# A change to a kernel

A Trainium2 kernel in Tile for eight cores. Each change is traced through the code before it is run; then its result is given, and at the end why.

## The inputs

From the reference program:

~~~python
D_MODEL = 1024
BATCH = 1
SEQ = 2048
DEPTH = 1
GRID_W = 64
CTX_LEN = 256
N_HEADS = 16
N_KV_HEADS = 4
HEAD_DIM = D_MODEL // N_HEADS
Q_GROUP = N_HEADS // N_KV_HEADS
WINDOW = 128
BLOCK = 128
ROPE_THETA = 10000.0
N_POOL_GROUPS = 4
POOL_WINDOWS = (2, 4, 8, 16)
POOL_WIDTH = D_MODEL // 2
POOL_GROUP_DIM = POOL_WIDTH // N_POOL_GROUPS
Q_WIDTH = N_HEADS * HEAD_DIM
KV_WIDTH = N_KV_HEADS * HEAD_DIM
N_BRANCHES = 2
GATE_WIDTH = N_BRANCHES * D_MODEL
IN_WIDTH = Q_WIDTH + 2 * KV_WIDTH + POOL_WIDTH + GATE_WIDTH
D_FF = 4 * D_MODEL
N_MOD = 6
ALPHA = (2.0 * DEPTH) ** 0.25
BETA = (8.0 * DEPTH) ** -0.25
LN_EPS = 1e-6
NEG_INF = -1e30
kernel_name = "hybrid_pool_swa_dit_block"
_first_inputs = setup_float32
_narrow_inputs = setup_float32
~~~

The reference program's inputs, by name, type and shape, before any split over the cores:

~~~text
x: bfloat16 [1, 2048, 1024]
c: bfloat16 [1, 1024]
ctx: bfloat16 [1, 256, 1024]
c_ctx: bfloat16 [1024]
w_ada: bfloat16 [1, 1024, 6144]
b_ada: bfloat16 [1, 6144]
w_in: bfloat16 [1, 1024, 4096]
w_attn_branch: bfloat16 [1, 1024, 1024]
w_pool: bfloat16 [1, 4, 128, 256]
pool_scale: bfloat16 [1, 1024]
attn_sink: bfloat16 [1, 16]
w_out: bfloat16 [1, 1024, 1024]
ln1_g: bfloat16 [1, 1024]
ln1_b: bfloat16 [1, 1024]
w_mlp_in: bfloat16 [1, 1024, 4096]
w_mlp_out: bfloat16 [1, 4096, 1024]
ln2_g: bfloat16 [1, 1024]
ln2_b: bfloat16 [1, 1024]
~~~

## The kernel

This version passes the check below.

~~~python
import math
import ml_dtypes
import numpy as np
import concourse.bass as bass
from concourse import mybir
from concourse.libnrt import PhysicalAddress, get_dma_mask_from_physical, logical_to_physical_core_id
F32 = mybir.dt.float32
BF = mybir.dt.bfloat16
ACT = mybir.ActivationFunctionType
OP = mybir.AluOpType
ET = mybir.EngineType
D = 1024
ALPHA = 2.0 ** 0.25
EPS = 1e-6
NC = 8
ROWS = 256
GROUPS = [list(range(NC))]
def input_shard_spec():
    rows = (None, ("core_a", "core_b", "hbm"), None)
    return {"x": rows, "ctx": rows}
def _tables():
    bf = ml_dtypes.bfloat16
    d = np.arange(128) % 64
    half, dd = d // 32, d % 32
    inv = 1.0 / (10000.0 ** ((dd % 16) / 16.0))
    sign = np.where(dd < 16, -1.0, 1.0)
    cs = np.zeros((NC, 128, 2, ROWS), np.float64)
    for p in range(NC):
        pos = np.arange(ROWS) + p * ROWS
        coord = np.where(half[:, None] == 0, (pos // 64)[None], (pos % 64)[None])
        ang = coord * inv[:, None]
        cs[p, :, 0] = np.cos(ang)
        cs[p, :, 1] = np.sin(ang) * sign[:, None]
    sq = np.zeros((128, 2, 128))
    sq[:, 0] = np.eye(128)
    partner = np.where(dd < 16, np.arange(128) + 16, np.arange(128) - 16)
    sq[partner, 1, np.arange(128)] = 1.0
    j, i = np.arange(128)[:, None], np.arange(128)[None]
    mk = np.zeros((NC, 128, 2, 2, 128))
    mk[:, :, :, 0] = (j >= i)[None, :, None]
    mk[:, :, :, 1] = (j <= i)[None, :, None]
    mk[0, :, 0, 0] = 0.0
    mk[NC - 1, :, 1, 1] = 0.0
    ic = np.zeros((NC, 4, ROWS))
    t = np.arange(2048)
    for g, w in enumerate((2, 4, 8, 16)):
        cnt = np.clip(t + w // 2, 0, 2048) - np.clip(t - w // 2, 0, 2048)
        ic[:, g] = (1.0 / cnt).reshape(NC, ROWS)
    fl = np.ones((NC, 2))
    fl[0, 0] = 0.0
    fl[NC - 1, 1] = 0.0
    one = np.zeros((NC, 2, 128))
    one[4:, 0] = 1.0
    one[4:6, 1] = 1.0
    return dict(
        cs=cs.astype(bf), sq=sq.astype(bf), mk=mk.astype(bf), ic=ic.astype(bf),
        fl=fl.astype(np.float32), one=one.astype(bf),
    )
def kernel(tc, ins, outs):
    nc = tc.nc
    out = outs[0]
    T = {k: nc.inline_tensor(v, name="tbl_" + k) for k, v in _tables().items()}
    x, ctx = ins["x"], ins["ctx"]
    w_ada, w_in = ins["w_ada"][0], ins["w_in"][0]
    w_ab, w_pool, w_out = ins["w_attn_branch"][0], ins["w_pool"][0], ins["w_out"][0]
    w1, w2 = ins["w_mlp_in"][0], ins["w_mlp_out"][0]
    from contextlib import ExitStack
    es = ExitStack()
    with es:
        const = es.enter_context(tc.sbuf_pool(name="const", bufs=1))
        ring = es.enter_context(tc.sbuf_pool(name="ring", bufs=10))
        small = es.enter_context(tc.sbuf_pool(name="small", bufs=4))
        mid = es.enter_context(tc.sbuf_pool(name="mid", bufs=1))
        psum = es.enter_context(tc.psum_pool(name="psum", bufs=4))
        psz = es.enter_context(tc.psum_pool(name="psz", bufs=1))
        def acc(name="acc"):
            return psum.tile([128, 512], F32, name=name, tag="acc")
        pid = nc.sync.partition_id()
        wz = const.tile([128, 256], BF, name="wz")
        nc.vector.memset(wz[:], 0.0)
        x_both = const.tile([128, 2, D], BF, name="x_both")
        x_own = [x_both[:, i, :] for i in range(2)]
        cT = [const.tile([128, 8], BF, name=f"cT{i}") for i in range(2)]
        nc.scalar.dma_start(out=x_both[:], in_=x[0].rearrange("(n p) d -> p n d", p=128))
        nc.scalar.dma_start(out=cT[0][:], in_=ins["c"][0].rearrange("(p j) -> p j", j=8))
        nc.scalar.dma_start(out=cT[1][:], in_=ins["c_ctx"].rearrange("(p j) -> p j", j=8))
        wa_v = w_ada.rearrange("(p j) n -> p j n", j=8)
        wa1 = ring.tile([128, 8, 512], BF, name="wa1", tag="ring")
        nc.sync.dma_start(out=wa1[:, :, 0:256], in_=wa_v[:, :, bass.ds(pid * 256, 256)])
        sq = const.tile([128, 2, 128], BF, name="sq")
        nc.sync.dma_start(out=sq[:], in_=T["sq"][:])
        b_ada = ins["b_ada"]
        bada1 = const.tile([1, 256], BF, name="bada1")
        nc.sync.dma_start(out=bada1[:], in_=b_ada[0:1, bass.ds(pid * 256, 256)])
        one = const.tile([1, 2, 128], BF, name="one")
        nc.sync.dma_start(out=one[:], in_=T["one"][bass.ds(pid, 1)])
        ident = sq[:, 0, :]
        att_cm = tc.sbuf_pool(name="att", bufs=1)
        att = att_cm.__enter__()
        early_cm = tc.sbuf_pool(name="early", bufs=1)
        early = early_cm.__enter__()
        cx = early.tile([32, D], BF, name="cx")
        w_in_v = w_in.rearrange("(k p) n -> p k n", p=128)
        w_k = early.tile([128, 8, 256], BF, name="w_k")
        w_v = [early.tile([128, 4, 256], BF, name=f"w_v{i}") for i in range(2)]
        nc.sync.dma_start(out=w_k[:], in_=w_in_v[:, :, 1024:1280])
        nc.sync.dma_start(out=w_v[0][:], in_=w_in_v[:, 0:4, 1280:1536])
        first = tc.manual_schedule(engines={ET.PE, ET.DVE, ET.Activation})
        first.__enter__()
        ones = const.tile([128, 2], BF, name="ones")
        nc.vector.memset(ones[:], 1.0)
        mhalf = const.tile([128, 1], F32, name="mhalf")
        nc.vector.memset(mhalf[:], -0.5)
        def warm(n):
            for _ in range(n):
                w_ = acc("warm")
                nc.tensor.matmul(w_[:, 0:256], wz[:, 0:128], wz[:], start=True, stop=True)
        th = small.tile([128, 2, 8], F32, name="th", bufs=1)
        nc.scalar.activation(th[:, 0, 0:1], wz[:, 0:1], ACT.Tanh)
        sc = const.tile([128, 8, 2], BF, name="sc")
        thx = small.tile([128, 2, 8], F32, name="thx", bufs=1)
        for i in range(2):
            nc.scalar.activation(th[:, i, :], cT[i][:], ACT.Tanh, scale=0.5)
        m1 = const.tile([128, 2, 2], F32, name="m1")
        g1all = const.tile([128, 8, 4], F32, name="g1all")
        def mod_cols(ps, w, n, ncol, bias, flag):
            for c in range(n):
                o_ = ps[:, c * ncol:c * ncol + ncol]
                cc_ = slice(c * 128, c * 128 + 128)
                nc.tensor.matmul(o_, bias[0:1, cc_], ones[0:1, 0:ncol], start=True, stop=False)
                nc.tensor.matmul(o_, flag, ones[0:1, 0:ncol], start=False, stop=False)
                for j in range(8):
                    nc.tensor.matmul(o_, w[:, j, cc_], sc[:, j, 0:ncol], start=False, stop=(j == 7))
        def mod1_send():
            pm = acc("pm1")
            mod_cols(pm, wa1, 2, 2, bada1, one[0:1, 0, :])
            add = nc.scalar.activation(m1[:].rearrange("p a b -> p (a b)"), pm[:, 0:4], ACT.Copy)
            with tc.collective(replica_groups=GROUPS, shared_outs=[g1all[:]], sems=1) as cc:
                inc = cc.remote_dma_broadcast_einops(g1all[:], m1[:].rearrange("p a b -> p (a b)"), remote_sem=cc.sems[0], repeat="R p f -> S p R f")
                cc.wait_inc(cc.sems[0], inc, acquire=[g1all[:]])
            return add
        def bn(src, n=128):
            st = small.tile([128, 2, 6], F32, name="st")[0:n]
            for h in range(2):
                nc.vector.bn_stats(st[:, h, :], src[:, h * 512:h * 512 + 512])
            return st
        def bn_end(st, n=128):
            mv = small.tile([128, 2], F32, name="mv")[0:n]
            ve = small.tile([128, 1], F32, name="ve")[0:n]
            rs = small.tile([128, 1], F32, name="rs")[0:n]
            nc.vector.bn_aggr(mv, st.rearrange("p a b -> p (a b)"))
            nc.vector.tensor_scalar(ve, mv[:, 1:2], EPS, None, OP.add)
            nc.gpsimd.tensor_tensor(rs, ve, mhalf[0:n], OP.pow)
            return mv, rs
        uO = [early.tile([128, ROWS], BF, name=f"uO{k}") for k in range(8)]
        def normalize(src, st):
            xn = early.tile([128, D], BF, name="xn", bufs=2)
            nc.vector.tensor_scalar(xn[:], src, st[0][:, 0:1], st[1], OP.subtract, OP.mult)
            return xn
        def transposes(xns):
            tps = [psum.tile([128, 4, ROWS], BF, name="tp", tag="acc") for _ in range(2)]
            for i, xn in enumerate(xns):
                for k in range(8):
                    nc.tensor.transpose(tps[k % 2][:, k // 2, i * 128:i * 128 + 128], xn[:, k * 128:k * 128 + 128], ident)
                warm(1 + i)
            return tps
        def modulate(tps, dst):
            for k in range(8):
                cl = slice(k % 2 * 2, k % 2 * 2 + 1)
                s_, b_ = g1all[:, 4 + k // 2, cl], g1all[:, k // 2, cl]
                if k % 2:
                    nc.scalar.activation(dst[k][:], tps[1][:, k // 2, :], ACT.Identity, bias=b_, scale=s_)
                else:
                    nc.vector.tensor_scalar(dst[k][:], tps[0][:, k // 2, :], s_, b_, OP.mult, OP.add)
        warm(27)
        st0 = bn_end(bn(x_own[0]))
        for i in range(2):
            nc.vector.scalar_tensor_tensor(thx[:, i, :], th[:, i, :], 1.0, cT[i][:], OP.add, OP.mult)
        nc.vector.tensor_scalar(sc[:].rearrange("p j c -> p c j"), thx[:], 0.5, None, OP.mult)
        jk = early.tile([128, D], BF, name="jk")
        sm = small.tile([128, 2], F32, name="sm", bufs=1)
        m_2 = small.tile([128, 1], F32, name="m_2", bufs=1)
        mv1 = small.tile([128, 1], F32, name="mv1", bufs=1)
        ve1 = small.tile([128, 1], F32, name="ve1", bufs=1)
        rs1 = small.tile([128, 1], F32, name="rs1", bufs=1)
        nc.scalar.activation(jk[:], x_own[1], ACT.Copy, accum_out=sm[:, 0:1])
        nc.scalar.activation(jk[:], x_own[1], ACT.Square, scale=1.0 / 32.0, accum_out=sm[:, 1:2])
        m1_add = mod1_send()
        nc.vector.tensor_scalar(mv1[:], sm[:, 0:1], 1.0 / D, None, OP.mult)
        nc.vector.tensor_tensor(m_2[:], mv1[:], mv1[:], OP.mult)
        nc.vector.scalar_tensor_tensor(ve1[:], sm[:, 1:2], EPS, m_2[:], OP.add, OP.subtract)
        nc.gpsimd.tensor_tensor(rs1[:], ve1[:], mhalf[:], OP.pow)
        st1 = (mv1[:], rs1[:])
        xn_o = [normalize(x_own[i], st) for i, st in enumerate((st0, st1))]
        def queue_after(inst, prev):
            tc.add_manual_dep(inst.ins, prev.ins.name, mybir.DependencyInfo(mybir.DependencyClass.NoSync, mybir.DependencyReason.DATA), reason="queue order")
            return inst
        first_load, hold = [], [m1_add]
        def load(dst, src):
            d = nc.sync.dma_start(out=dst, in_=src)
            if not first_load:
                tc.add_manual_dep(d.ins, hold[-1].ins.name, mybir.DependencyInfo(mybir.DependencyClass.Sync, mybir.DependencyReason.DATA), reason="after the exchange's source")
                first_load.append(d)
            else:
                queue_after(d, first_load[0])
            return d
        def load_ring(src, name):
            t = ring.tile([128, 8, 512], BF, name=name, tag="ring")
            load(t[:], src)
            return t
        def win(cols):
            return w_in.rearrange("(k p) n -> p k n", p=128)[:, :, cols]
        def load_g(i):
            return load_ring(win(slice(2048 + i * 512, 2560 + i * 512)), f"w_g{i}")
        def regroup(i, raw_q):
            t_ = ring.tile([128, 8, 512], BF, name=f"w_q{i}", tag="ring")
            for k in range(8):
                nc.vector.tensor_copy(t_[:, k, :].rearrange("p (j hh d) -> p hh j d", j=4, hh=2), raw_q[:, k, :].rearrange("p (hh j d) -> p hh j d", hh=2, j=4))
            return t_
        load(w_v[1][:], w_in_v[:, 4:8, 1280:1536])
        load(cx[:], ctx[0])
        w_p = load_ring(win(slice(1536, 2048)), "w_p")
        cs = const.tile([128, 2, ROWS], BF, name="cs")
        load(cs[:], T["cs"][bass.ds(pid, 1)])
        wa2 = load_ring(wa_v[:, :, bass.ds(pid * 512 + 2048, 512)], "wa2")
        bada2 = const.tile([1, 512], BF, name="bada2")
        load(bada2[:], b_ada[0:1, bass.ds(pid * 512 + 2048, 512)])
        w_g = [load_g(0), load_g(1)]
        warm(4)
        tp_o = transposes(xn_o)
        modulate(tp_o, uO)
        slab = [att.tile([128, 552], BF, name=f"slab{i}") for i in range(4)]
        sk = [s_[:, 0:256].rearrange("p (c t) -> p c t", c=2) for s_ in slab]
        sv = [s_[:, 256:520].rearrange("p (h e) -> p h e", h=4) for s_ in slab]
        sp_ = [s_[:, 520:552].rearrange("p (g t) -> p g t", g=4) for s_ in slab]
        vc = att.tile([128, 2, 4, 66], BF, name="vc")
        nc.vector.memset(vc[:, :, :, 64:66], 1.0)
        for i in (1, 2):
            nc.vector.memset(sv[i][:, :, 64:66], 1.0)
        qT = [att.tile([128, 2, 4, 128], BF, name=f"qT{i}") for i in range(2)]
        tg = [mid.tile([128, 4, ROWS], BF, name=f"tg{i}") for i in range(4)]
        NE = 272
        pe = att.tile([128, 4, NE], BF, name="pe")
        kvc = att.tile([128, 4, 32], BF, name="kvc")
        kvall = att.tile([128, 8, 4, 32], BF, name="kvall")
        uC = early.tile([128, 4, 2, 32], BF, name="uC")
        m2 = const.tile([128, 4], F32, name="m2")
        g2all = const.tile([128, 8, 4], F32, name="g2all")
        def proj2(lhs, rhs, name):
            ps = acc(name)
            for c in range(2):
                for k in range(8):
                    nc.tensor.matmul(ps[:, c * 256:c * 256 + 256], lhs(c, k), rhs(k), start=(k == 0), stop=(k == 7))
            return ps
        def v_proj(i):
            ps = acc("pv")
            for k in range(8):
                nc.tensor.matmul(ps[:, 0:256], uO[k][:, i * 128 - 128:i * 128], w_v[k // 4][:, k % 4, :], start=(k == 0), stop=(k == 7))
            nc.scalar.activation(sv[i][:, :, 0:64], ps[:, 0:256].rearrange("p (h d) -> p h d", h=4), ACT.Copy)
        def p_proj(g):
            ps = acc("pp")
            for k in range(8):
                nc.tensor.matmul(ps[:, 0:256], w_p[:, k, g * 128:g * 128 + 128], uO[k][:], start=(k == 0), stop=(k == 7))
            nc.scalar.activation(pe[:, g, 8:264], ps[:, 0:256], ACT.Copy)
        def rope_raw(ps):
            raw = att.tile([128, 512], BF, name="raw", bufs=3)
            nc.scalar.activation(raw[:], ps[:], ACT.Copy)
            return raw
        def rope_perm(raw):
            pp = acc("prm")
            nc.tensor.matmul(pp[:], sq[:, 1, :], raw[:], start=True, stop=True)
            return pp
        def rope_mix(raw, pp, cos, sin, split):
            t2 = att.tile([128, 512], BF, name="t2", bufs=2)
            nc.vector.tensor_tensor(split(raw[:]), split(raw[:]), cos, OP.mult)
            nc.vector.tensor_tensor(split(t2[:]), split(pp[:]), sin, OP.mult)
            return t2
        def gate_pair(i, parts=(0, 1, 2, 3), open_=[]):
            if parts[0] == 0:
                open_.append(acc("pg"))
            ps = open_[-1]
            for part in parts:
                c2, ks = part // 2, range(part % 2 * 4, part % 2 * 4 + 4)
                c = i * 2 + c2
                for k in ks:
                    nc.tensor.matmul(ps[:, c2 * 256:c2 * 256 + 256], w_g[c // 4][:, k, (c % 4) * 128:(c % 4) * 128 + 128], uO[k][:], start=(k == 0), stop=(k == 7))
            if parts[-1] == 3:
                nc.scalar.activation(tg[i // 2][:, i % 2 * 2:i % 2 * 2 + 2, :].rearrange("p c t -> p (c t)"), ps[:], ACT.Tanh, scale=0.5)
        pks = [acc("pk") for _ in range(2)]
        for k in range(8):
            for c in range(2):
                nc.tensor.matmul(pks[c][:, 0:256], w_k[:, k, c * 128:c * 128 + 128], uO[k][:], start=(k == 0), stop=(k == 7))
        raw_ko = att.tile([128, 512], BF, name="raw", bufs=3)
        for c in range(2):
            nc.scalar.activation(raw_ko[:, c * 256:c * 256 + 256], pks[c][:, 0:256], ACT.Copy)
        st_c = bn_end(bn(cx[:], n=32), n=32)
        xn_c = early.tile([32, D], BF, name="xn_c")
        nc.vector.tensor_scalar(xn_c[:], cx[:], st_c[0][:, 0:1], st_c[1], OP.subtract, OP.mult)
        for i in (1, 2):
            v_proj(i)
        tp_c = psum.tile([128, 4, 2, 32], BF, name="tp_c", tag="acc")
        for k in range(8):
            nc.tensor.transpose(tp_c[:, k // 2, k % 2, :], xn_c[:, k * 128:k * 128 + 128], sq[0:32, 0, 0:32])
        pp_ko = rope_perm(raw_ko)
        g1c = g1all[:].rearrange("p r (j c) -> p c r j", c=2)
        tcx = early.tile([128, 4, 2, 32], F32, name="tcx")
        nc.vector.tensor_tensor(tcx[:], tp_c[:], g1c[:, 1, 4:8].unsqueeze(3).to_broadcast([128, 4, 2, 32]), OP.mult)
        nc.vector.tensor_tensor(uC[:], tcx[:], g1c[:, 1, 0:4].unsqueeze(3).to_broadcast([128, 4, 2, 32]), OP.add)
        for g in range(4):
            p_proj(g)
            if g == 1:
                pc_ = acc("pkc")
                for ch in range(4):
                    for k in range(8):
                        nc.tensor.matmul(pc_[:, ch * 32:ch * 32 + 32], (w_k[:, k, :] if ch < 2 else w_v[k // 4][:, k % 4, :])[:, ch % 2 * 128:ch % 2 * 128 + 128], uC[:, k // 2, k % 2, :], start=(k == 0), stop=(k == 7))
                nc.scalar.activation(kvc[:].rearrange("p a b -> p (a b)"), pc_[:, 0:128], ACT.Copy)
        bc = lambda a: a.unsqueeze(1).to_broadcast([128, 2, 256])
        two = lambda v: v.rearrange("p (c t) -> p c t", c=2)
        t2 = rope_mix(raw_ko, pp_ko, bc(cs[:, 0]), bc(cs[:, 1]), two)
        for i in (1, 2):
            ts_ = slice(i * 128 - 128, i * 128)
            nc.vector.tensor_tensor(sk[i], two(raw_ko[:])[:, :, ts_], two(t2[:])[:, :, ts_], OP.add)
        nc.vector.tensor_copy(sp_[1], pe[:, :, 8:16])
        slab_done = nc.vector.tensor_copy(sp_[2], pe[:, :, 256:264])
        del first_load[0]
        hold.append(slab_done)
        w_qr = [load_ring(win(slice(i * 512, i * 512 + 512)), f"w_qr{i}") for i in range(2)]
        mk = const.tile([128, 2, 2, 128], BF, name="mk")
        load(mk[:], T["mk"][bass.ds(pid, 1)])
        sink = const.tile([128, 16], F32, name="sink")
        sinkb = const.tile([128, 16], BF, name="sinkb")
        load(sinkb[:], ins["attn_sink"][0:1, :].to_broadcast([128, 16]))
        pm2 = acc("pm2")
        mod_cols(pm2, wa2, 4, 1, bada2, one[0:1, 1, :])
        nc.vector.tensor_copy(m2[:], pm2[:, 0:4])
        with tc.collective(replica_groups=GROUPS, shared_outs=[kvall[:], g2all[:], slab[0][:], slab[3][:]], sems=3) as cc:
            flat = "p a b -> p (a b)"
            for arm in tc.SwitchCoreId([ET.Pool]):
                r = arm.logical % NC
                phys = [logical_to_physical_core_id(arm.logical - r + i, arm.node_id_4) for i in range(NC)]
                mask = 0xFFFF
                for p in phys:
                    mask &= get_dma_mask_from_physical(p, phys[0])
                inc0 = cc.remote_dma_broadcast_einops(kvall[:].rearrange("p r a b -> p r (a b)"), kvc[:].rearrange(flat), remote_sem=cc.sems[0], repeat="R p f -> S p R f")
                for dst, src, to in ((slab[3], slab[1], (r + NC - 1) % NC), (slab[0], slab[2], (r + 1) % NC)):
                    a_ = PhysicalAddress.from_phys(phys[to])
                    cc.remote_dma(dst[:], src[:], remote_sem=cc.sems[2], pid=a_.pnc, routing_id=arm.pa.rid, dma_engine_mask=mask)
                inc1 = cc.remote_dma_broadcast_einops(g2all[:], m2[:], remote_sem=cc.sems[1], repeat="R p f -> S p R f")
                cc.wait_inc(cc.sems[0], inc0, acquire=[kvall[:]])
                cc.wait_inc(cc.sems[2], 2 * mask.bit_count(), acquire=[slab[0][:], slab[3][:]])
                cc.wait_inc(cc.sems[1], inc1, acquire=[g2all[:]])
        def vc_rows():
            vcp = psum.tile([128, 2, 2, 128], BF, name="vcp", tag="acc")
            for i in range(2):
                for v in range(2):
                    nc.tensor.transpose(vcp[:, i, v, :], kc[:, 2 + v, i * 128:i * 128 + 128], ident)
            nc.vector.tensor_copy(vc[:, :, :, 0:64], vcp[:].rearrange("p i v (b d) -> p i (v b) d", b=2))
        csq = cs[:].unsqueeze(2).to_broadcast([128, 2, 2, 256])
        def q_part(kp, jj, c, open_=[]):
            if c == 0:
                open_.append(acc("pq"))
            ps = open_[-1]
            cq = slice((jj * 2 + c) * 128, (jj * 2 + c) * 128 + 128)
            for k in range(8):
                nc.tensor.matmul(ps[:, c * 256:c * 256 + 256], w_q[kp][:, k, cq], uO[k][:], start=(k == 0), stop=(k == 7))
            if c == 1:
                raws[kp, jj] = rope_raw(ps)
        raws, q_done = {}, []
        def q_fin(kp, jj):
            raw = raws[kp, jj]
            pp = rope_perm(raw)
            jt = lambda v: v.rearrange("p (j t) -> p j t", j=2)
            t2 = rope_mix(raw, pp, csq[:, 0], csq[:, 1], jt)
            s4 = lambda v: v.rearrange("p (j t q) -> p t j q", j=2, t=2)
            q_done.append(nc.vector.tensor_tensor(qT[kp][:, :, jj * 2:jj * 2 + 2, :], s4(raw[:]), s4(t2[:]), OP.add))
        gate_pair(0)
        gate_pair(1)
        kvt = att.tile([128, 4, 8, 32], BF, name="kvt")
        nc.vector.tensor_copy(kvt[:].rearrange("p c r t -> p r c t"), kvall[:])
        kc = kvt[:].rearrange("p c r t -> p c (r t)")
        w_q = [regroup(0, w_qr[0])]
        gate_pair(2)
        vc_rows()
        nc.vector.tensor_scalar(sink[:], sinkb[:], 80.0, None, OP.min)
        nc.scalar.activation(sink[:], sink[:], ACT.Exp)
        w_q.append(regroup(1, w_qr[1]))
        gate_pair(3)
        for jj in range(2):
            for c in range(2):
                q_part(0, jj, c)
        q_part(1, 0, 0)
        q_fin(0, 0)
        q_part(1, 0, 1)
        q_fin(0, 1)
        q_part(1, 1, 0)
        q_part(1, 1, 1)
        first.__exit__(None, None, None)
        second = tc.manual_schedule(engines={ET.PE})
        second.__enter__()
        fl = const.tile([128, 2], F32, name="fl")
        load(fl[:], T["fl"][bass.ds(pid, 1)].to_broadcast([128, 2]))
        ic = const.tile([128, 4, ROWS], BF, name="ic")
        load(ic[:].rearrange("p g t -> p (g t)"), T["ic"][bass.ds(pid, 1)].rearrange("o g t -> o (g t)").to_broadcast([128, 4 * ROWS]))
        w_g.append(load_g(2))
        w_g.append(load_g(3))
        w_pl = const.tile([128, 4, 256], BF, name="w_pl")
        load(w_pl[:], w_pool.rearrange("g c d -> c g d"))
        ps_col = const.tile([128, 8], BF, name="ps_col")
        load(ps_col[:], ins["pool_scale"][0].rearrange("(k p) -> p k", p=128))
        w_abt = [load_ring(w_ab.rearrange("(k p) n -> p k n", p=128)[:, :, i * 512:i * 512 + 512], f"w_ab{i}") for i in range(2)]
        w_ot = [load_ring(w_out.rearrange("(k p) n -> p k n", p=128)[:, :, i * 512:i * 512 + 512], f"w_o{i}") for i in range(2)]
        lnb = {}
        for nm in ("ln1_g", "ln1_b", "ln2_g", "ln2_b"):
            lnb[nm] = const.tile([128, D], BF, name=nm)
            load(lnb[nm][:], ins[nm][0:1, :].to_broadcast([128, D]))
        attnT = [[mid.tile([128, 4, 128], BF, name=f"attnT{t}{h}") for h in range(2)] for t in range(2)]
        ao = [mid.tile([128, 16, 64], BF, name=f"ao{t}") for t in range(2)]
        den = att.tile([128, 2, 16], F32, name="den")
        rec = att.tile([128, 2, 16], F32, name="rec")
        s2 = att.tile([128, 4, NE], BF, name="s2")
        s4 = att.tile([128, 3, NE], BF, name="s4")
        pooled = mid.tile([128, 4, ROWS], BF, name="pooled")
        psf = const.tile([128, 8], F32, name="psf")
        g2bf = const.tile([128, 8, 4], BF, name="g2bf")
        gb = const.tile([128, 2, D], BF, name="gb")
        def pooling():
            queue_after(nc.vector.tensor_scalar(pe[:, :, 0:8], sp_[0], fl[:, 0:1], None, OP.mult), q_done[-1])
            queue_after(nc.vector.tensor_scalar(pe[:, :, 264:272], sp_[3], fl[:, 1:2], None, OP.mult), q_done[-1])
            nc.vector.tensor_tensor(s2[:, :, 0:271], pe[:, :, 0:271], pe[:, :, 1:272], OP.add)
            nc.vector.tensor_tensor(pooled[:, 0, :], s2[:, 0, 7:263], ic[:, 0, :], OP.mult)
            nc.vector.tensor_tensor(s4[:, :, 0:269], s2[:, 1:4, 0:269], s2[:, 1:4, 2:271], OP.add)
            nc.vector.tensor_tensor(pooled[:, 1, :], s4[:, 0, 6:262], ic[:, 1, :], OP.mult)
            nc.vector.tensor_tensor(s2[:, 2:4, 0:265], s4[:, 1:3, 0:265], s4[:, 1:3, 4:269], OP.add)
            nc.vector.tensor_tensor(pooled[:, 2, :], s2[:, 2, 4:260], ic[:, 2, :], OP.mult)
            nc.vector.tensor_tensor(s4[:, 2, 0:257], s2[:, 3, 0:257], s2[:, 3, 8:265], OP.add)
            nc.vector.tensor_tensor(pooled[:, 3, :], s4[:, 2, 0:256], ic[:, 3, :], OP.mult)
            q_done.append(nc.vector.tensor_tensor(pooled[:], pooled[:], pe[:, :, 8:264], OP.subtract))
        def mod2_use(gi):
            if gi == 0:
                queue_after(nc.vector.tensor_copy(g2bf[:], g2all[:]), q_done[-1])
            r0, f = ((0, 0.5 / ALPHA), (6, 1.0 / ALPHA))[gi]
            for h in range(2):
                pb = psz.tile([128, 2, 512], F32, name="pbz", tag="z", bufs=2)[:, 0, :] if gi else acc("pb")[:]
                for c in range(4):
                    nc.tensor.matmul(pb[:, c * 128:c * 128 + 128], g2bf[:, r0 + h, c:c + 1].to_broadcast([128, 128]), ident, start=True, stop=True)
                dst = gb[:, gi, h * 512:h * 512 + 512]
                if gi:
                    nc.scalar.activation(dst, pb, ACT.Copy, scale=f)
                else:
                    q_done.append(queue_after(nc.vector.tensor_scalar(dst, pb, f, None, OP.mult), q_done[-1]))
        def pool_gate(c):
            nc.vector.tensor_scalar(tg[2 + c // 4][:, c % 4, :], tg[2 + c // 4][:, c % 4, :], 1.0, psf[:, c:c + 1], OP.add, OP.mult)
        def pool_out(c2):
            pl = acc("ppl")
            for c1 in range(2):
                c = c2 * 2 + c1
                nc.tensor.matmul(pl[:, c1 * 256:c1 * 256 + 256], w_pl[:, c // 2, (c % 2) * 128:(c % 2) * 128 + 128], pooled[:, c // 2, :], start=True, stop=True)
            d_ = tg[2 + c2 // 2][:, c2 % 2 * 2:c2 % 2 * 2 + 2, :].rearrange("p c t -> p (c t)")
            nc.vector.tensor_tensor(d_, pl[:], d_, OP.mult)
        def psf_cast():
            queue_after(nc.vector.tensor_copy(psf[:], ps_col[:]), q_done[-1])
        def scores(t, kp, kt):
            sps = psz.tile([128, 2, 512], F32, name="sps", tag="z", bufs=2)
            for b in range(2):
                sl = slice(b * 64, b * 64 + 64)
                if kt < 3:
                    kk = sk[t + kt][sl, kp, :]
                else:
                    kk = kc[sl, kp, (kt - 3) * 128:(kt - 3) * 128 + 128]
                nc.tensor.matmul(sps[:, b, :], kk, qT[kp][sl, t].rearrange("p j q -> p (j q)"), start=True, stop=True)
            pt_ = att.tile([128, 2, 512], BF, name="pt_", bufs=8)
            nc.scalar.activation(pt_[:], sps[:], ACT.Exp, scale=0.125)
            if kt in (0, 2):
                mv_ = pt_[:].rearrange("p b (j q) -> p (b j) q", j=4)
                mb = mk[:, t, kt // 2, :].unsqueeze(1).to_broadcast([128, 8, 128])
                eng = nc.vector if t == kp == 1 and kt == 2 else nc.gpsimd
                eng.tensor_tensor(mv_, mv_, mb, OP.mult)
            return pt_
        ao_done = []
        def scale_wo(i, ks, prev=None):
            for k in ks:
                queue_after(nc.vector.tensor_tensor(w_ot[i][:, k, :], w_ot[i][:, k, :], gb[:, 0, i * 512:i * 512 + 512], OP.mult), prev or ao_done[-1])
        def v_of(t, kt, kv, n):
            return sv[t + kt][:, kv, 0:n] if kt < 3 else vc[:, kt - 3, kv, 0:n]
        def weighted(t, kp, b, pts):
            kv = kp * 2 + b
            pa = acc("pa")
            for j in range(4):
                for n, kt in enumerate(KTS):
                    nc.tensor.matmul(pa[:, j * 65:j * 65 + 65], pts[kt][:, b, j * 128:j * 128 + 128], v_of(t, kt, kv, 65), start=(n == 0), stop=(n == 4))
            pav = pa[:, 0:260].rearrange("p (j e) -> p j e", j=4)
            hs = slice(kv * 4, kv * 4 + 4)
            nc.vector.tensor_tensor(den[:, t, hs], pav[:, :, 64], sink[:, hs], OP.add)
            nc.vector.tensor_scalar(ok[:, t, hs], pav[:, :, 64], 1e25, None, OP.is_le)
            nc.vector.scalar_tensor_tensor(okb[:, t, hs], den[:, t, hs], 1e-25, ok[:, t, hs], OP.is_ge, OP.mult)
            nc.vector.reciprocal(rec[:, t, hs], den[:, t, hs])
            ao_done.append(None)
            ao_done[-1] = nc.vector.tensor_tensor(ao[t][:, hs, :], pav[:, :, 0:64], rec[:, t, hs].unsqueeze(2).to_broadcast([128, 4, 64]), OP.mult)
        KTS = (0, 2, 1, 3, 4)
        from functools import partial
        ok = att.tile([128, 2, 16], F32, name="ok")
        okb = att.tile([128, 2, 16], BF, name="okb")
        n_ok = att.tile([1, 1], mybir.dt.int32, name="n_ok")
        def count_ok():
            pc = acc("pc")
            nc.tensor.matmul(pc[0:1, 0:32], ones[:, 0:1], okb[:].rearrange("p t h -> p (t h)"), start=True, stop=True)
            with nc.allow_low_precision(reason="a sum of ones, exact in int32"):
                nc.vector.tensor_reduce(n_ok[:], pc[0:1, 0:32], axis=mybir.AxisListType.X, op=OP.add)
        def q_fins():
            q_fin(1, 0)
            q_fin(1, 1)
            pooling()
        def q_fins():
            q_fin(1, 0)
            q_fin(1, 1)
            pooling()
        gq = [partial(gate_pair, i, (h,)) for i in (4, 5, 6) for h in range(4)]
        pe_fill = [q_fins] + gq[0:6] + [partial(mod2_use, 0)] + gq[6:]
        dve_fill = {(1, 0, 4): (0, range(4)), (1, 1, 0): (0, range(4, 8)), (1, 1, 3): (1, range(4))}
        def next_fill(n=1):
            for _ in range(n):
                if pe_fill:
                    pe_fill.pop(0)()
        prev = None
        for kp in range(2):
            for t in range(2):
                pts = {}
                for n, kt in enumerate(KTS):
                    pts[kt] = scores(t, kp, kt)
                    if n == 1 and prev is not None:
                        weighted(*prev[:2], 0, prev[2])
                    elif n == 2 and prev is not None:
                        weighted(*prev[:2], 1, prev[2])
                    else:
                        next_fill()
                    if (kp, t, n) in dve_fill:
                        scale_wo(*dve_fill[kp, t, n])
                prev = (t, kp, pts)
        weighted(*prev[:2], 0, prev[2])
        weighted(*prev[:2], 1, prev[2])
        next_fill(100)
        gate_pair(7, (0, 1))
        count_ok()
        psf_cast()
        for c in range(6):
            pool_gate(c)
        pool_out(0)
        pool_out(1)
        gate_pair(7, (2, 3))
        early_cm.__exit__(None, None, None)
        n_val = nc.values_load(n_ok[0:1, 0:1], min_val=0, max_val=4096)
        with tc.sbuf_pool(name="again", bufs=1) as again, tc.If(n_val < 4096):
            mbias = again.tile([128, 2, 2, 128], F32, name="mbias")
            for t in range(2):
                for i in range(2):
                    pm_ = psum.tile([128, 128], BF, name="pm_", tag="acc")
                    nc.tensor.transpose(pm_[:], mk[:, t, i, :], ident)
                    nc.vector.tensor_scalar(mbias[:, t, i, :], pm_[:], 1.0, 1e30, OP.subtract, OP.mult)
            sraw = again.tile([128, 16], F32, name="sraw")
            nc.vector.tensor_copy(sraw[:], sinkb[:])
            qs = again.tile([128, 2, 2, 128], BF, name="qs")
            with tc.For_i(0, 4, hint_engines=()) as j:
                for kp in range(2):
                    nc.vector.tensor_copy(qs[:, kp], qT[kp][:, :, bass.ds(j, 1), :].rearrange("p t o q -> p t (o q)"))
                for t, kp, b in [(t, kp, b) for t in range(2) for kp in range(2) for b in range(2)]:
                    kv, sl = kp * 2 + b, slice(b * 64, b * 64 + 64)
                    hd = bass.ds(j + kv * 4, 1)
                    sps = psz.tile([128, 2, 512], F32, name="sag", tag="z", bufs=2)
                    q_ = qs[sl, kp, t, :]
                    for n in range(3):
                        nc.tensor.matmul(sps[:, 0, n * 128:n * 128 + 128], q_, sk[t + n][sl, kp, :], start=True, stop=True)
                    nc.tensor.matmul(sps[:, 1, 0:256], q_, kc[sl, kp, :], start=True, stop=True)
                    sa = again.tile([128, 640], F32, name="sa", bufs=2)
                    nc.scalar.activation(sa[:, 0:384], sps[:, 0, 0:384], ACT.Copy, scale=0.125)
                    nc.scalar.activation(sa[:, 384:640], sps[:, 1, 0:256], ACT.Copy, scale=0.125)
                    for i in range(2):
                        nc.vector.tensor_tensor(sa[:, i * 256:i * 256 + 128], sa[:, i * 256:i * 256 + 128], mbias[:, t, i, :], OP.add)
                    mx = again.tile([128, 4], F32, name="mx", bufs=2)
                    nc.vector.tensor_reduce(mx[:, 0:1], sa[:], axis=mybir.AxisListType.X, op=OP.max)
                    nc.vector.tensor_tensor(mx[:, 0:1], mx[:, 0:1], sraw[:, hd], OP.max)
                    nc.vector.tensor_scalar(mx[:, 1:2], mx[:, 0:1], -1.0, None, OP.mult)
                    pr = again.tile([128, 640], BF, name="pr", bufs=2)
                    dn = again.tile([128, 2], F32, name="dn", bufs=2)
                    nc.scalar.activation(pr[:], sa[:], ACT.Exp, bias=mx[:, 1:2], accum_out=dn[:, 0:1])
                    nc.scalar.activation(dn[:, 1:2], sraw[:, hd], ACT.Exp, bias=mx[:, 1:2])
                    nc.vector.tensor_tensor(dn[:, 0:1], dn[:, 0:1], dn[:, 1:2], OP.add)
                    nc.vector.reciprocal(dn[:, 1:2], dn[:, 0:1])
                    tpp = psum.tile([128, 5, 128], BF, name="tpp", tag="acc")
                    for kt in range(5):
                        nc.tensor.transpose(tpp[:, kt, :], pr[:, kt * 128:kt * 128 + 128], ident)
                    prT = again.tile([128, 5, 128], BF, name="prT", bufs=2)
                    nc.vector.tensor_copy(prT[:], tpp[:])
                    po = acc("po")
                    for kt in range(5):
                        nc.tensor.matmul(po[:, 0:64], prT[:, kt, :], v_of(t, kt, kv, 64), start=(kt == 0), stop=(kt == 4))
                    nc.vector.tensor_scalar(ao[t][:, hd, :].rearrange("p o d -> p (o d)"), po[:, 0:64], dn[:, 1:2], None, OP.mult)
        att_cm.__exit__(None, None, None)
        late = es.enter_context(tc.sbuf_pool(name="late", bufs=1, reuse_waits="tile"))
        mT = [[mid.tile([128, 4, 128], BF, name=f"mT{t}{f}") for f in range(2)] for t in range(2)]
        x1 = [late.tile([128, D], BF, name=f"x1_{t}") for t in range(2)]
        u2T = [[late.tile([128, 128], BF, name=f"u2T{t}{k}") for k in range(8)] for t in range(2)]
        tps = {}
        def attn_t(t):
            tps = [psum.tile([128, 4, 128], BF, name="tpa", tag="acc") for _ in range(2)]
            for k in range(8):
                nc.tensor.transpose(tps[k // 4][:, k % 4, :], ao[t][:, 2 * k:2 * k + 2, :].rearrange("p h d -> p (h d)"), ident)
            nc.scalar.activation(attnT[t][0][:], tps[0][:], ACT.Copy)
            q_done.append(nc.vector.tensor_copy(attnT[t][1][:], tps[1][:]))
        def merge(t, f):
            tcol = slice(t * 128, t * 128 + 128)
            pa = acc("pad")
            for c4 in range(4):
                for k in range(8):
                    nc.tensor.matmul(pa[:, c4 * 128:c4 * 128 + 128], w_abt[f][:, k, c4 * 128:c4 * 128 + 128], attnT[t][k // 4][:, k % 4, :], start=(k == 0), stop=(k == 7))
            ma = mid.tile([128, 4, 128], BF, name="ma", bufs=2)
            nc.vector.scalar_tensor_tensor(ma[:], tg[f][:, :, tcol], 1.0, pa[:].rearrange("p (c t) -> p c t", c=4), OP.add, OP.mult)
            nc.vector.tensor_tensor(mT[t][f][:], ma[:], tg[2 + f][:, :, tcol], OP.add)
        def out_start(t, n, ks, zs):
            if ks[0] == 0:
                nc.tensor.matmul(zs[n], ident, x_own[t][:, n * 512:n * 512 + 512], start=True, stop=False)
            for k in ks:
                nc.tensor.matmul(zs[n], mT[t][k // 4][:, k % 4, :], w_ot[n][:, k, :], start=False, stop=(k == 7))
        def out_norm(t, zs):
            st = small.tile([128, 2, 6], F32, name="st2")
            for h in range(2):
                nc.vector.bn_stats(st[:, h, :], zs[h])
            mv = small.tile([128, 2], F32, name="mv2")
            ve = small.tile([128, 1], F32, name="ve2")
            rs = small.tile([128, 1], F32, name="rs2")
            nc.vector.bn_aggr(mv[:], st[:].rearrange("p a b -> p (a b)"))
            nc.vector.tensor_scalar(ve[:], mv[:, 1:2], EPS / ALPHA ** 2, None, OP.add)
            nc.gpsimd.tensor_tensor(rs[:], ve[:], mhalf[:], OP.pow)
            hc = [slice(h * 512, h * 512 + 512) for h in range(2)]
            onf = [late.tile([128, 512], F32, name=f"onf{h}", bufs=1) for h in range(2)]
            for h in range(2):
                nc.vector.scalar_tensor_tensor(onf[h][:], zs[h], mv[:, 0:1], lnb["ln1_g"][:, hc[h]], OP.subtract, OP.mult)
            st_ = small.tile([128, 2, 6], F32, name="st")
            for h in range(2):
                nc.vector.scalar_tensor_tensor(x1[t][:, hc[h]], onf[h][:], rs[:], lnb["ln1_b"][:, hc[h]], OP.mult, OP.add)
                nc.vector.bn_stats(st_[:, h, :], x1[t][:, hc[h]])
            mv = small.tile([128, 2], F32, name="mv")
            ve = small.tile([128, 1], F32, name="ve")
            rs = small.tile([128, 1], F32, name="rs")
            nc.vector.bn_aggr(mv[:], st_[:].rearrange("p a b -> p (a b)"))
            nc.vector.tensor_scalar(ve[:], mv[:, 1:2], EPS, None, OP.add)
            nc.gpsimd.tensor_tensor(rs[:], ve[:], mhalf[:], OP.pow)
            xn2 = late.tile([128, D], BF, name="xn2", bufs=2)
            q_done.append(nc.vector.tensor_scalar(xn2[:], x1[t][:], mv[:, 0:1], rs[:], OP.subtract, OP.mult))
            return xn2
        def acc_bf(name):
            return psum.tile([128, 8, 128], BF, name=name, tag="acc")
        def to_u2(t, xn2):
            tps = [psum.tile([128, 4, 128], BF, name="tp2", tag="acc") for _ in range(2)]
            for k in range(8):
                nc.tensor.transpose(tps[k % 2][:, k // 2, :], xn2[:, k * 128:k * 128 + 128], ident)
            for k in range(8):
                if k % 2:
                    nc.scalar.activation(u2T[t][k][:], tps[1][:, k // 2, :], ACT.Identity, bias=g2all[:, 2 + k // 4, k % 4:k % 4 + 1], scale=g2all[:, 4 + k // 4, k % 4:k % 4 + 1])
                else:
                    nc.vector.tensor_scalar(u2T[t][k][:], tps[0][:, k // 2, :], g2all[:, 4 + k // 4, k % 4:k % 4 + 1], g2all[:, 2 + k // 4, k % 4:k % 4 + 1], OP.mult, OP.add)
        attn_t(0)
        attn_t(1)
        pool_gate(6)
        pool_gate(7)
        pool_out(2)
        pool_out(3)
        merge(0, 0)
        merge(0, 1)
        merge(1, 0)
        scale_wo(1, range(4, 8), q_done[-1])
        z0 = [psz.tile([128, 2, 512], F32, name="z1", tag="z", bufs=2)[:, 0, :] for n in range(2)]
        for n in range(2):
            out_start(0, n, range(8), z0)
        xn2_0 = out_norm(0, z0)
        merge(1, 1)
        w1t = [load_ring(w1.rearrange("(k p) n -> p k n", p=128)[:, :, i * 512:i * 512 + 512], f"w1_{i}") for i in range(8)]
        hTs = [late.tile([128, 32, 128], BF, name=f"hT{t}", tag=f"hT{t}") for t in range(2)]
        w2v = w2.rearrange("(s k p) n -> s p k n", s=8, p=128)
        w2t = []
        for i in range(8):
            t_ = ring.tile([128, 4, 1024], BF, name=f"w2_{i}", tag="ring")
            load(t_[:], w2v[i])
            w2t.append(t_)
        def scale_w2(i):
            for k in range(4):
                queue_after(nc.vector.tensor_tensor(w2t[i][:, k, :], w2t[i][:, k, :], gb[:, 1, :], OP.mult), q_done[-1])
        def mlp_in(i, t, parts=(0, 1), open_=[]):
            if parts[0] == 0:
                open_.append(acc("ph"))
            ph = open_[-1]
            for c4 in range(parts[0] * 2, parts[-1] * 2 + 2):
                for k in range(8):
                    nc.tensor.matmul(ph[:, c4 * 128:c4 * 128 + 128], w1t[i][:, k, c4 * 128:c4 * 128 + 128], u2T[t][k][:], start=(k == 0), stop=(k == 7))
            if parts[-1] == 1:
                rl = late.tile([128, 512], BF, name="rl", bufs=3)
                nc.scalar.activation(rl[:], ph[:], ACT.Relu)
                v = rl[:].rearrange("p (c t) -> p c t", c=4)
                nc.vector.tensor_tensor(hTs[t][:, i * 4:i * 4 + 4, :], v, v, OP.mult)
        z1 = [acc("z1")[:] for n in range(2)]
        for n in range(2):
            out_start(1, n, range(4), z1)
        out_start(1, 0, range(4, 8), z1)
        to_u2(0, xn2_0)
        mod2_use(1)
        out_start(1, 1, range(4, 8), z1)
        xn2_1 = out_norm(1, z1)
        for i in range(3):
            mlp_in(i, 0)
        mlp_in(3, 0, (0,))
        to_u2(1, xn2_1)
        mlp_in(3, 0, (1,))
        for i in range(4):
            mlp_in(i, 1)
        for i in range(4, 8):
            mlp_in(i, 0)
            mlp_in(i, 1)
        for i in range(8):
            scale_w2(i)
        def to_rank0(pieces, stores):
            with tc.collective(replica_groups=GROUPS, shared_outs=[ga for ga, _ in pieces], sems=len(pieces), alternate_barrier_sems=True) as cc:
                for arm in tc.SwitchCoreId([ET.Pool, ET.SP]):
                    r = arm.logical % NC
                    base = arm.logical - r
                    phys = [logical_to_physical_core_id(base + i, arm.node_id_4) for i in range(NC)]
                    masks = [get_dma_mask_from_physical(p, phys[0]) for p in phys]
                    dst = PhysicalAddress.from_phys(phys[0])
                    for i, (ga, og) in enumerate(pieces):
                        cc.remote_dma(ga[:, r, :], og[:], remote_sem=cc.sems[i], pid=dst.pnc, routing_id=arm.pa.rid, dma_engine_mask=masks[r])
                    if r == 0:
                        for i, ((ga, _), dst_) in enumerate(zip(pieces, stores)):
                            cc.wait_inc(cc.sems[i], sum(m.bit_count() for m in masks), acquire=[ga])
                            nc.sync.dma_start(out=dst_, in_=ga)
        ov = out[0].rearrange("(r t p) d -> t p r d", r=8, t=2)
        quarter = [slice(i * 256, i * 256 + 256) for i in range(4)]
        for t in range(2):
            zt = [acc("z2") for n in range(3)]
            cols = (slice(0, 512), quarter[2], quarter[3])
            zq = [zt[0][:, 0:256], zt[0][:, 256:512], zt[1][:, 0:256], zt[2][:, 0:256]]
            st = small.tile([128, 4, 6], F32, name="st4")
            for n in range(3):
                z_ = zt[n][:, 0:512 if n == 0 else 256]
                nc.tensor.matmul(z_, ident, x1[t][:, cols[n]], start=True, stop=False)
                for kf in range(32):
                    nc.tensor.matmul(z_, hTs[t][:, kf, :], w2t[kf // 4][:, kf % 4, cols[n]], start=False, stop=(kf == 31))
                for q in ((0, 1), (2,), (3,))[n]:
                    nc.vector.bn_stats(st[:, q, :], zq[q])
            mv = small.tile([128, 2], F32, name="mv2")
            nc.vector.bn_aggr(mv[:], st[:].rearrange("p a b -> p (a b)"))
            ve = small.tile([128, 1], F32, name="ve2")
            rs = small.tile([128, 1], F32, name="rs2")
            nc.vector.tensor_scalar(ve[:], mv[:, 1:2], EPS / ALPHA ** 2, None, OP.add)
            nc.gpsimd.tensor_tensor(rs[:], ve[:], mhalf[:], OP.pow)
            onf = late.tile([128, 512], F32, name="onf0", bufs=1)
            nc.vector.scalar_tensor_tensor(onf[:], zt[0][:], mv[:, 0:1], lnb["ln2_g"][:, 0:512], OP.subtract, OP.mult)
            nm_ = small.tile([128, 1], F32, name="nmr2")
            nc.vector.scalar_tensor_tensor(nm_[:], mv[:, 0:1], -1.0, rs[:], OP.mult, OP.mult)
            pieces = []
            for q in range(4):
                og = late.tile([128, 256], BF, name=f"og{q}", bufs=1)
                if q < 2:
                    nc.vector.scalar_tensor_tensor(og[:], onf[:, quarter[q]], rs[:], lnb["ln2_b"][:, quarter[q]], OP.mult, OP.add)
                else:
                    on = late.tile([128, 256], BF, name="on", bufs=2)
                    nc.scalar.activation(on[:], zq[q], ACT.Identity, bias=nm_[:], scale=rs[:])
                    nc.vector.tensor_tensor(on[:], on[:], lnb["ln2_g"][:, quarter[q]], OP.mult)
                    nc.vector.tensor_tensor(og[:], on[:], lnb["ln2_b"][:, quarter[q]], OP.add)
                if t == 0 and q % 2 == 0:
                    gah = ring.tile([128, 8, 512], BF, name=f"ga{t}{q}", tag="ring")
                ga = gah[:, :, q % 2 * 256:q % 2 * 256 + 256] if t == 0 else ring.tile([128, 8, 256], BF, name=f"ga{t}{q}", tag="ring")[:]
                pieces.append((ga, og))
            to_rank0(pieces, [ov[t, :, :, quarter[q]] for q in range(4)])
        second.__exit__(None, None, None)
~~~

## The check

Each version is built for the chip and then run in the instruction-level simulator with its race detector on. The run must end, and the outputs must be finite and agree with the reference within bounds. A version can fail by a data race, a semaphore race, a deadlock, NaN or inf, wrong values, a read of memory that it has not written, or a refusal by the build. The simulator fills memory that was never written with NaN and refuses most reads of bytes that still belong to an earlier tile. Tile gives a tile its slot at its first write; tiles of one tag take their slots in the order in which the code first writes them, while other ready work may be reordered; a deadlock over slots is found when the kernel is built.

## Change 1, to the kernel above

~~~diff
--- before.py
+++ after.py
@@ -185,12 +185,12 @@
         rs1 = small.tile([128, 1], F32, name="rs1", bufs=1)
         nc.scalar.activation(jk[:], x_own[1], ACT.Copy, accum_out=sm[:, 0:1])
         nc.scalar.activation(jk[:], x_own[1], ACT.Square, scale=1.0 / 32.0, accum_out=sm[:, 1:2])
-        m1_add = mod1_send()
         nc.vector.tensor_scalar(mv1[:], sm[:, 0:1], 1.0 / D, None, OP.mult)
         nc.vector.tensor_tensor(m_2[:], mv1[:], mv1[:], OP.mult)
         nc.vector.scalar_tensor_tensor(ve1[:], sm[:, 1:2], EPS, m_2[:], OP.add, OP.subtract)
         nc.gpsimd.tensor_tensor(rs1[:], ve1[:], mhalf[:], OP.pow)
         st1 = (mv1[:], rs1[:])
+        m1_add = mod1_send()
         xn_o = [normalize(x_own[i], st) for i, st in enumerate((st0, st1))]
         def queue_after(inst, prev):
             tc.add_manual_dep(inst.ins, prev.ins.name, mybir.DependencyInfo(mybir.DependencyClass.NoSync, mybir.DependencyReason.DATA), reason="queue order")
@@ -202,7 +202,8 @@
                 tc.add_manual_dep(d.ins, hold[-1].ins.name, mybir.DependencyInfo(mybir.DependencyClass.Sync, mybir.DependencyReason.DATA), reason="after the exchange's source")
                 first_load.append(d)
             else:
-                queue_after(d, first_load[0])
+                queue_after(d, first_load[-1])
+                first_load.append(d)
             return d
         def load_ring(src, name):
             t = ring.tile([128, 8, 512], BF, name=name, tag="ring")
@@ -322,7 +323,7 @@
             nc.vector.tensor_tensor(sk[i], two(raw_ko[:])[:, :, ts_], two(t2[:])[:, :, ts_], OP.add)
         nc.vector.tensor_copy(sp_[1], pe[:, :, 8:16])
         slab_done = nc.vector.tensor_copy(sp_[2], pe[:, :, 256:264])
-        del first_load[0]
+        del first_load[:]
         hold.append(slab_done)
         w_qr = [load_ring(win(slice(i * 512, i * 512 + 512)), f"w_qr{i}") for i in range(2)]
         mk = const.tile([128, 2, 2, 128], BF, name="mk")
@@ -606,6 +607,8 @@
                 nc.tensor.transpose(tps[k // 4][:, k % 4, :], ao[t][:, 2 * k:2 * k + 2, :].rearrange("p h d -> p (h d)"), ident)
             nc.scalar.activation(attnT[t][0][:], tps[0][:], ACT.Copy)
             q_done.append(nc.vector.tensor_copy(attnT[t][1][:], tps[1][:]))
+        tgp = mid.tile([128, 4, 128], BF, name="tgp")
+        nc.scalar.activation(tgp[:], tg[1][:, :, 128:256], ACT.Copy, bias=1.0)
         def merge(t, f):
             tcol = slice(t * 128, t * 128 + 128)
             pa = acc("pad")
@@ -613,8 +616,14 @@
                 for k in range(8):
                     nc.tensor.matmul(pa[:, c4 * 128:c4 * 128 + 128], w_abt[f][:, k, c4 * 128:c4 * 128 + 128], attnT[t][k // 4][:, k % 4, :], start=(k == 0), stop=(k == 7))
             ma = mid.tile([128, 4, 128], BF, name="ma", bufs=2)
-            nc.vector.scalar_tensor_tensor(ma[:], tg[f][:, :, tcol], 1.0, pa[:].rearrange("p (c t) -> p c t", c=4), OP.add, OP.mult)
-            nc.vector.tensor_tensor(mT[t][f][:], ma[:], tg[2 + f][:, :, tcol], OP.add)
+            pav = pa[:].rearrange("p (c t) -> p c t", c=4)
+            eng = nc.gpsimd if t == f == 1 else nc.vector
+            if t == f == 1:
+                nc.scalar.activation(ma[:], pav, ACT.Copy)
+                eng.tensor_tensor(ma[:], tgp[:], ma[:], OP.mult)
+            else:
+                eng.scalar_tensor_tensor(ma[:], tg[f][:, :, tcol], 1.0, pav, OP.add, OP.mult)
+            eng.tensor_tensor(mT[t][f][:], ma[:], tg[2 + f][:, :, tcol], OP.add)
         def out_start(t, n, ks, zs):
             if ks[0] == 0:
                 nc.tensor.matmul(zs[n], ident, x_own[t][:, n * 512:n * 512 + 512], start=True, stop=False)
@@ -657,7 +666,8 @@
                 if k % 2:
                     nc.scalar.activation(u2T[t][k][:], tps[1][:, k // 2, :], ACT.Identity, bias=g2all[:, 2 + k // 4, k % 4:k % 4 + 1], scale=g2all[:, 4 + k // 4, k % 4:k % 4 + 1])
                 else:
-                    nc.vector.tensor_scalar(u2T[t][k][:], tps[0][:, k // 2, :], g2all[:, 4 + k // 4, k % 4:k % 4 + 1], g2all[:, 2 + k // 4, k % 4:k % 4 + 1], OP.mult, OP.add)
+                    q_done.append(None)
+                    q_done[-1] = nc.vector.tensor_scalar(u2T[t][k][:], tps[0][:, k // 2, :], g2all[:, 4 + k // 4, k % 4:k % 4 + 1], g2all[:, 2 + k // 4, k % 4:k % 4 + 1], OP.mult, OP.add)
         attn_t(0)
         attn_t(1)
         pool_gate(6)
@@ -695,7 +705,8 @@
                 rl = late.tile([128, 512], BF, name="rl", bufs=3)
                 nc.scalar.activation(rl[:], ph[:], ACT.Relu)
                 v = rl[:].rearrange("p (c t) -> p c t", c=4)
-                nc.vector.tensor_tensor(hTs[t][:, i * 4:i * 4 + 4, :], v, v, OP.mult)
+                eng = nc.gpsimd if t == 0 and i < 4 else nc.vector
+                eng.tensor_tensor(hTs[t][:, i * 4:i * 4 + 4, :], v, v, OP.mult)
         z1 = [acc("z1")[:] for n in range(2)]
         for n in range(2):
             out_start(1, n, range(4), z1)
~~~

### Trace

**Step 1. The diff, hunk by hunk.**
- H1: `m1_add = mod1_send()` moves below the `rs1` chain. It touches the `pm1` PSUM tile, `m1`, `g1all` and one collective semaphore.
- H2: in `load`, each DMA now follows the previous one, and `first_load` grows.
- H3: `del first_load[:]` replaces `del first_load[0]`.
- H4: a new tile `tgp` in `mid`, [128,4,128] bf16, is written by ScalarE from `tg[1]`.
- H5: `merge(1,1)` goes to ScalarE plus GpSimd, through `ma` and `mT[1][1]`.
- H6: `to_u2` appends its DVE instructions to `q_done`.
- H7: the squares for `t == 0 and i < 4` go to GpSimd, with `rl` as input and `hTs[0]` as output.

**Step 2. H1: does any manual queue change, and does anything read a value that is not yet written?** PE, DVE and Activation follow code order in this region. `mod1_send` issues matmuls on PE, one `ACT.Copy` on ScalarE, and the collective. The lines it passes are three DVE instructions and one `nc.gpsimd.tensor_tensor(rs1...)`. None is on PE or ScalarE, so ScalarE keeps Copy, Square, then the `m1` copy, and DVE keeps its order. `sc` is still written above, by `nc.vector.tensor_scalar(sc[:]...)`. On GpSimd, `rs1` needs only `ve1` and `mhalf`, both from local data, so putting it before the exchange adds no wait on another core. `g1all` is first read in `modulate`, after `acquire=[g1all[:]]`. `m1_add` is still defined before `first_load, hold = [], [m1_add]`. H1 orders nothing against itself.

**Step 3. H2 and H3: is each index valid, and is the first load of each batch still held?**
- Trip 1: `w_v[1]` finds the list empty, gets the Sync dependency on `m1_add`, and is appended.
- Trip 2: `cx` follows `first_load[-1]`, which is `w_v[1]`.
- Trip 3: `w_p` follows `cx`. The batch ends with `w_g1` at eight entries (`w_v[1]`, `cx`, `w_p`, `cs`, `wa2`, `bada2`, `w_g0`, `w_g1`).
- `del first_load[:]` empties all eight, so `w_qr0` again finds an empty list and takes the Sync dependency on `slab_done`.

The deletion matches the longer list; a deletion of one entry would have lost the hold.

**Step 4. Can the strict chain of loads deadlock over ring slots?** The ring has 10 slots. First writes come in the order `wa1, w_p, wa2, w_g0, w_g1, w_qr0, w_qr1, w_q0, w_q1, w_g2`, which fills 10. Next come `w_g3, w_ab0, w_ab1, w_o0, w_o1`, which need five slots. `wa1`, `w_p` and `wa2` die in the projections, and `w_qr0` and `w_qr1` die in `regroup`: five, all finished by code in the first region. None of those readers needs a load that is later in the chain.

The eight `w1` tiles then take the slots of `w_q0, w_q1, w_g0..w_g3` and `w_ab0, w_ab1`. The last is freed by `merge(1,1)`, which reads none of `w1`. `w2_0` and `w2_1` take the slots of `w_o0` and `w_o1` after `out_start(1, 1, range(4, 8), z1)`. `w2_2` takes that of `w1_0` after `mlp_in(0, 1)`, and `w2_7` that of `w1_5` after `mlp_in(5, 1)`. These come before the final z2 matmuls.

Does a load without a ring slot get stuck behind one that waits? `mk`, `sinkb`, `fl`, `ic`, `w_pl`, `ps_col` and the four `lnb` loads all sit before `w1_0`. `lnb` sits behind `w_o1`, whose slot was shown free. The first batch holds everything `slab_done` needs (`w_v[1]`, `cx`, `w_p`, `cs`), so `w_qr0` waiting on it closes no loop. The chain runs forward only.

**Step 5. Do the new edges cross the `tc.If` badly?** `w1_0` now follows the `ln2_b` load, which is before the block. The old edge went from `w1_0` to `w_qr0`, also before the block. Both point backward in program order, so no edge asks an instruction to follow one that is placed later.

**Step 6. H4: are the bytes of `tg[1]` final when read, and is the instruction legal?** `tg[i // 2]` puts `gate_pair(2)` and `gate_pair(3)` into `tg[1]`, channels 0-1 and 2-3, all 256 columns. Both are issued in the first region. `pool_gate` and `pool_out` write only `tg[2 + ...]`, so `tg[1]` is not altered later. The slice `[:, :, 128:256]` is [128,4,128], equal to `tgp`. The Trainium skill's ScalarE page gives `func(scale * in + bias)` with immediate scale and bias, so `bias=1.0` yields 1 + tanh. How the builder takes a float bias with `Copy` is not in the printed lines; the operand itself is one the engine has.

Space: `tgp` adds 1,024 bytes per partition. At the time `early` and `att` are both open, ring is 81,920, const about 26,300, mid 25,600, att about 42,000, early about 24,100, and small near 3,000. That is about 203,000 against roughly 212,900 bytes. More than 5 KiB remains.

**Step 7. H5: does GpSimd touch PSUM, and is the value the same?** At `t = f = 1`, `eng = nc.gpsimd`. The PSUM view `pav` is read only by `nc.scalar.activation(ma[:], pav, ACT.Copy)`. The GpSimd operands are `tgp`, `ma`, `tg[3][:, :, 128:256]` and `mT[1][1]`, all SBUF, so the PSUM page's ban on GpSimd is respected. At (0,0), (0,1) and (1,0) the else arm keeps DVE with PSUM input, as before.

Value: old (tanh + 1)·pa + tg3; new `tgp`·`ma` + tg3. The cost is two extra bf16 roundings, each a relative 2^-9 at most, on one quarter of the merge. That is of the size of roundings already present in `ma` and `mT`.

Does consecutive Pool work read stale bytes? The second instruction reads `ma` on the same partitions the first wrote, so each core reads its own sixteen; Tile tracks the dependency in any case. In-place `ma` is one element in, one out. `ma` has two slots: the fourth use reuses that of `merge(0,1)`, whose readers are done on DVE and tracked. `out_start(1, n, range(4), z1)` reads `mT[1][0]`; `mT[1][1]` enters only with `range(4, 8)`.

**Step 8. H6: does the changed `q_done[-1]` make a cycle?** After `to_u2(0)` the newest entry is its k = 6 DVE instruction. `mod2_use(1)` takes the `gi` branch with a ScalarE copy and does not read `q_done`. `out_norm(1)` appends `xn2`, then `to_u2(1)` appends k = 0, 2, 4, 6. `scale_w2` at i = 0, 4 and 7 therefore follows k = 6 of `to_u2(1)`, on DVE itself. That instruction depends on `xn2_1`, transposes and `g2all`, none of which depends on scaled `w2`. The `append(None)` is overwritten in the next statement and never reaches `queue_after`.

**Step 9. H7: operands and slots.** `rl` is SBUF bf16, written by ScalarE's Relu; `hTs[0][:, i*4:i*4+4, :]` is SBUF, [128,4,128], equal to `v`. For i = 0, 1, 2, 3 GpSimd writes chunks 0..15; for i = 4..7 DVE writes 16..31, disjoint. `rl` has three slots: the fourth use waits for GpSimd's first square. GpSimd's neighbours are the `rs` powers of `out_norm(1)` and, later, those of the z2 loop and `to_rank0`. The powers of `out_norm(1)` need `z1`, hence `merge(1,1)`, and no square. The z2 powers and the sends of `to_rank0` follow the squares of their own `hTs[t]` by data. No loop appears, and PSUM `ph` is still released by ScalarE alone.

**Step 10. Weighing.** No fault was found. The riskiest new access is GpSimd's work in `merge(1,1)`, closed by `nc.scalar.activation(ma[:], pav, ACT.Copy)`, which keeps PSUM away from GpSimd. The riskiest ordering is the load chain, closed by the five ring slots freed in the first region. The residual doubt is the float bias on `Copy` and unseen scheduler behaviour. The forecast is a pass.

Verdict before the run: it passes the check (chance of passing: 88 in 100).

### Result

The version passed the check.

## Why change 1 passed

A near version deadlocked:

~~~text
concourse.bass_interp.DeadlockException: Deadlock detected!
Tile tg1_5173 (needed by I-5174, InstActivation from kernel.py::611) is waiting for a slot of tag 'tg1' (without tag= or offset=, a tile's tag is its name) of pool 'mid' (bufs=1); all of that tag's slots are held by tg1_338.
Tile w2_0_5422 (needed by I-5423, InstDMACopy from kernel.py::200) is waiting for a slot of tag 'ring' of pool 'ring' (bufs=10); all of that tag's slots are held by w1_0_5404, w1_1_5406, w1_2_5408, w1_3_5410, w1_4_5412, w1_5_5414, w1_6_5416, w1_7_5418, w_o0_4339, w_o1_4341.
If the tiles on a line above must be live at the same time, raise bufs= for their tag or give some of them another tag.
[cut]
~~~

From that version to this one:

~~~diff
--- before.py
+++ after.py
@@ -608,6 +608,6 @@
             nc.scalar.activation(attnT[t][0][:], tps[0][:], ACT.Copy)
             q_done.append(nc.vector.tensor_copy(attnT[t][1][:], tps[1][:]))
-        tg1 = mid.tile([128, 4, 128], BF, name="tg1")
-        nc.scalar.activation(tg1[:], tg[1][:, :, 128:256], ACT.Copy, bias=1.0)
+        tgp = mid.tile([128, 4, 128], BF, name="tgp")
+        nc.scalar.activation(tgp[:], tg[1][:, :, 128:256], ACT.Copy, bias=1.0)
         def merge(t, f):
             tcol = slice(t * 128, t * 128 + 128)
@@ -621,5 +621,5 @@
             if t == f == 1:
                 nc.scalar.activation(ma[:], pav, ACT.Copy)
-                eng.tensor_tensor(ma[:], tg1[:], ma[:], OP.mult)
+                eng.tensor_tensor(ma[:], tgp[:], ma[:], OP.mult)
             else:
                 eng.scalar_tensor_tensor(ma[:], tg[f][:, :, tcol], 1.0, pav, OP.add, OP.mult)
~~~

The change's most fragile point is the new allocation `tgp = mid.tile([128, 4, 128], BF, name="tgp")`. A tile without `tag=` or `offset=` takes its name as its tag, as the message states, and pool `mid` has `bufs=1`. The four gate tiles come from the same pool as `name=f"tg{i}"`, so `tg1` is already the tag of `tg[1]`. The name `tgp` makes a tag of its own, and the new tile's first write needs no slot that another tile holds.

The near version used `name="tg1"`. Its first write, I-5174, waits for the one slot, held by `tg1_338`. That same instruction reads `tg[1][:, :, 128:256]`, and `merge(0, 1)` reads `tg[1]` too. A slot is released only after all accessors of its tile, so I-5174 waits on a release that needs I-5174.

The other risk, GpSimd in `merge(1, 1)`, is closed by `nc.scalar.activation(ma[:], pav, ACT.Copy)`: ScalarE reads the PSUM tile, and GpSimd gets SBUF operands only, as the PSUM page requires.

On a chip. No chip run of this version is shown, and a pass in the simulator leaves that open.

The trace in hindsight. The forecast was right. Two numbers in it are false, and neither changes the verdict. Step 7 bounds each bf16 rounding by a relative 2^-9, but with eight significant bits the bound is 2^-8. Step 6 puts `small` near 3,000 bytes, while its tiles, padded to 32 bytes, add up to about 2,100, so the room left is larger than stated. The recounts hold: eight loads in the first batch, ten ring tiles before `w_g3`, five more from `w_g3` to `w_o1`, 25,600 bytes in `mid`, two extra roundings. Step 7 closed the PSUM risk, and step 4 the ring; the holders in the near version's message, eight `w1` tiles with `w_o0` and `w_o1`, match step 4's list. Step 6 checked bytes, shape and space of `tgp` but not its tag, the point that separates this version from the near one. Step 6 left open how the builder takes `bias=1.0` with `ACT.Copy`; the pass settles that for build and simulator.

To carry over. When a change adds a tile to a pool with `bufs=1`, compare its name, which is its tag when neither `tag=` nor `offset=` is given, with the names of live tiles there, f-string names expanded, above all when its first write reads one of them.
